# A change to a kernel

A Trainium2 kernel in raw Bass. Each change is traced through the code before it is run; then its result is given, and at the end why.

## The inputs

From the reference program:

~~~python
D_MODEL = 1024
BATCH = 1
SEQ = 256
DEPTH = 2
N_MIXERS = 2
N_HEADS = 8
HEAD_DIM = D_MODEL // N_HEADS
DIFF_HALF = HEAD_DIM // 2
MOBA_BLOCK = 256
MOBA_TOPK = 3
Q_BLOCK = 128
D_FF = -(-8 * D_MODEL // (3 * 256)) * 256
N_BUCKETS = 32
MAX_EXACT = N_BUCKETS // 2
MAX_DISTANCE = 2048
N_MOBA_LAYERS = (DEPTH + 1) // 2
N_DIFF_LAYERS = DEPTH // 2
RMS_EPS = 1e-6
NEG_INF = -1e30
DEPTH_2 = 1
D_MIX = D_MODEL
D_POOL = D_MIX // 2
D_LRU = D_MIX - D_POOL
POOL_WINDOWS = (2, 4, 8, 16)
N_POOL_GROUPS = len(POOL_WINDOWS)
POOL_GROUP_WIDTH = D_POOL // N_POOL_GROUPS
LRU_HEADS = 8
LRU_BLOCK = D_LRU // LRU_HEADS
CONV_WIDTH = 4
LRU_C = 8.0
D_FF_2 = 4 * D_MODEL
PLE_DIM = 256
D_IN_PROJ = D_POOL + D_LRU + D_LRU
_drawn_inputs = setup_inputs
def setup_inputs(seed=0):
    out = dict(first_inputs(seed))
    for name, value in second_inputs(seed + 1).items():
        if name != "x":
            out[name + "_2"] = value
    return out
def setup_inputs(seed=0):
    import zlib
    import numpy as np
    out = dict(_drawn_inputs(seed))
    spreads = {}
    factors = {'pool_b_2': 8.0,
     'pool_scale_2': 3.873,
     'conv_b_2': 8.0,
     'gate_a_b_2': 64.0,
     'gate_x_b_2': 64.0,
     'norm_ple_g_2': 36.693,
     'b_ple_gate_2': 200.0}
    for name, (base, spread) in spreads.items():
        noise = np.random.default_rng([zlib.crc32(name.encode()), seed]).standard_normal(out[name].shape)
        drawn = base * np.exp(spread * noise) if base else spread * noise
        out[name] = __import__('jax').numpy.asarray(drawn.astype(out[name].dtype))
    for name, factor in factors.items():
        out[name] = (out[name] * factor).astype(out[name].dtype)
    return out
~~~

## The kernel

This version passes the check below. Parts that the changes do not touch are left out, as marked.

~~~python
import math
from contextlib import ExitStack
import numpy as np
import concourse.bass as bass
from concourse import mybir
F32 = mybir.dt.float32
F32R = mybir.dt.float32r
BF16 = mybir.dt.bfloat16
ACT = mybir.ActivationFunctionType
ALU = mybir.AluOpType
AX_X = mybir.AxisListType.X
P = 128
D = 1024
KT = D // P
S = 256
ST = S // P
HALF_D = D // 2
DEPTH = 2
HEADS = 8
HD = D // HEADS
HALF = HD // 2
# ... lines 22 to 34 left out
LRU_BLOCK = 64
# ... lines 36 to 42 left out
FF_CHUNKS = D_FF // 256
# ... lines 44 to 54 left out
SH_A, SC_A, G_A, SH_F, SC_F, G_F = range(6)
# ... lines 56 to 58 left out
MISC = 3
FF_ACC = [4, 5, 6, 7]
OP_ACC = [[0, 1, 4, 7], [1, 2, 4, 7]]
FF_FIRST = [acc[0:2] for acc in OP_ACC]
# ... lines 63 to 65 left out
QK_TOKENS, QK_TURNED = [4, 5], [6, 7]
LRU_TOKENS, LRU_TURNED, RSTD_BANK = [2, 3], [4, 5], 6
UP_TOKENS, UP_TURNED = [0, 3], [1, 0]
# ... lines 69 to 79 stand in the diff
R_NORM, R_MIX, R_MLP, R_PLE, R_CONV_W, R_CONV_B, R_GA_B, R_GX_B, R_L, R_POOL_B, R_POOL_S = (
    0, 64, 72, 80, 88, 104, 108, 112, 116, 120, 124)
N_VECTORS = 11
N_LATE = 6
LRUC_STEPS = 17
FIRST_TWO = (SC_A, SH_A)
ADA = [(0, FIRST_TWO[m // 4], m % 4, (m + 1) % 3, m // 4) for m in range(8)]
ADA += [(0, G_A + c3, kp, c3, c3) for kp in range(4) for c3 in range(3)]
ADA += [(l, g, kp, j % 3, SLOT_COLS if l else SLOT_GF) for j, (l, g, kp) in enumerate(
    [(l, g, kp) for i, later in enumerate(FFN_MODS)
     for l, g, kp in [(1, later, kp) for kp in range(4)] + [(0, G_F, i)]] + [(0, G_F, 3)])]
ADA += [(1, g, kp, (kp + 1) % 2, slot) for g, slot in ((G_A, SLOT_GA), (SC_F, SLOT_COLS), (G_F, SLOT_GF)) for kp in range(4)]
# ... lines 92 to 98 stand in the diff
    return sum(ADA[i][3] == ADA[m][3] for i in range(FIRST_MODS, m + 1))
def ada_last(m):
    return max(i for i in range(m) if ADA[i][3] == ADA[m][3])
TWO_LOADS = [first + h for first in (FFN[0], ATTN[1], FFN[1]) for h in range(2)]
class Slab:
    def __init__(self, first):
        self.first = first
    def __add__(self, k):
        return Slab(self.first + k)
    @property
    def raw_place(self):
        return self.first % RAW
    @property
    def loads(self):
        return sum(2 if i in TWO_LOADS else 1 for i in range(self.raw_place, self.first + 1, RAW))
    @property
    def place(self):
        return self.first % RING
    @property
    def bank(self):
        return self.first % 3
    def plus(self, k):
        return self.first + k
# ... lines 122 to 137 left out
def build(nc, x, c, rel_bias, ada_w, ada_b, norm_g, moba_w_qkv, moba_w_o, diff_w_qkv, diff_w_o, diff_lambda,
# ... lines 139 to 141 left out
    V, A, T, G = nc.vector, nc.scalar, nc.tensor, nc.gpsimd
# ... lines 143 to 145 left out
    with ExitStack() as ctx:
# ... lines 147 to 156 left out
        yg = sb("yg", [P, ST, D])
        grow = sb("grow", [P, D])
        h_hi = sb("h_hi", [P, KT, S], F32R)
        h_lo = sb("h_lo", [P, KT, S], F32R)
# ... lines 161 to 167 left out
        bias = sb("bias", [P, HEADS, S])
# ... lines 169 to 172 left out
        ident = sb("ident", [P, P])
        ones = sb("ones", [P, P])
        ones_r = sb("ones_r", [P, P], F32R)
        zeros = sb("zeros", [P, 512], BF16)
        diag = sb("diag", [P, ST, P])
        c_act = sb("c_act", [P, KT])
        mods = sb("mods", [P, 12, KT])
        gain = sb("gain", [P, 4, KT])
# ... lines 181 to 209 left out
        def hidden_parts(chunk):
            at = slice(4 + 2 * (chunk - 1), 6 + 2 * (chunk - 1))
# ... lines 212 to 228 left out
        mult = gate_r
# ... lines 230 to 237 left out
        up = yg[:].rearrange("p a b -> p (a b)")[:, 0:CT * (PADW + S)].rearrange("p (t s) -> p t s", t=CT)
# ... lines 239 to 241 left out
        bias_row = yg[:, 0]
        ps = ctx.enter_context(nc.psum_tensor("ps", [P, 8, 512], F32))
        def half(c):
            return slice(c * HALF_D, (c + 1) * HALF_D)
        def tokens(t):
# ... lines 247 to 252 stand in the diff
        slab_hi, slab_lo, slab_done = sem("slab_hi"), sem("slab_lo"), sem("slab_done")
        front_hi, front_lo = sem("front_hi"), sem("front_lo")
        first_mods = [sem(f"first_mods_{i}") for i in range(FIRST_MODS)]
        ada_loaded = [sem(f"ada_loaded_{i}") for i in range(ADA_RING)]
        ada_acc, ada_reduced, mod_ready, gain_ready = (
            sem(n) for n in ("ada_acc", "ada_reduced", "mod_ready", "gain_ready"))
# ... lines 259 to 273 left out
        xs_ready, diag_ready, turned, t_ready, t_act_ready, hi_ready, h_ready = (
            sem(n) for n in ("xs_ready", "diag_ready", "turned", "t_ready", "t_act_ready", "hi_ready", "h_ready"))
# ... lines 276 to 282 left out
        pt_done, pt_ready, pv_done, o_hi_ready, o_ready = (
            sem(n) for n in ("pt_done", "pt_ready", "pv_done", "o_hi_ready", "o_ready"))
# ... lines 285 to 311 left out
        def wait_acc(engine, a, t, c, slab):
            if t == 1 and c == 1:
                engine.wait_ge(slab_done, slab + 1)
# ... lines 315 to 327 left out
        def on_all(v, at):
            return bass.AP(v.tensor, at, [[0, P], [1, D]])
        block = ctx.enter_context(nc.Block())
        @block.sync
        def _(sp):
            def load(n, src, parts):
# ... lines 334 to 343 stand in the diff
                for g in range(2):
                    src = w.rearrange("(h k p) n -> p h k n", p=P, k=4)[:, h, :, g * second:g * second + 256]
                    sp.dma_start(as_halves(raw[:, n.raw_place])[:, :, g * 256:(g + 1) * 256], src)                        .then_inc(slab_loaded[n.raw_place], 16)
            sp.dma_start(rowsA[0:ROW_C, :], ada_b.rearrange("l (t p) -> (l t) p", p=P)).then_inc(rowsA_loaded, 16)
            sp.dma_start(rowsA[ROW_C:ROW_C + KT, :], row_tiles(c[0])).then_inc(rowsA_loaded, 16)
            sp.dma_start(rowsA[ROW_SUBLN:ROWS_A, :], diff_subln_g).then_inc(rowsA_loaded, 16)
            sp.dma_start(rel_rows[:], rel_bias).then_inc(rel_loaded, 16)
            def first_mod(m):
                if m == 6:
                    sp.wait_ge(ada_acc, summed(1))
                sp.dma_start(first_mod_place(m), rows(ada_w[0][:, ds(ADA[m][1] * D, D)], ADA[m][2])).then_inc(first_mods[m], 16)
            first_mod(0)
            first_mod(1)
            sp.dma_start(xt[:], x[0].rearrange("(t p) d -> p t d", p=P)).then_inc(x_loaded, 16)
# ... lines 358 to 371 left out
            for r, n, src in vectors:
                sp.dma_start(rowsB[r:r + n, :], src).then_inc(rows_loaded, 16)
# ... lines 374 to 396 left out
            sp.wait_ge(diag_zero, 1)
            late = [(p_in, p_2[0, 0].rearrange("(t p) d -> p t d", p=P)),
                    (small_w[:, 2], pool_w_2[0].rearrange("g c d -> c g d"))]
            for g, w in enumerate((gate_a_w_2, gate_x_w_2)):
                for hh in range(2):
                    at = slice(hh * LRU_BLOCK, (hh + 1) * LRU_BLOCK)
                    late.append((small_w[at, g, :, at], w[0].rearrange("(t h) i j -> h i t j", h=2)[hh]))
            assert len(late) == N_LATE
            for dst, src in late:
                sp.dma_start(dst, src).then_inc(late_loaded, 16)
# ... lines 407 to 423 left out
            sp.wait_ge(mix_ready, 2)
            sp.dma_start(grow[:], on_all(norm_final_g_2, 0)).then_inc(final_row_loaded, 16)
            sp.dma_start(brow, on_all(b_ple_gate_2, 0)).then_inc(brow_loaded, 16)
# ... lines 427 to 431 left out
            for n, (t, hc) in enumerate(BY_TILE):
                sp.wait_ge(out_ready, n + 1)
                sp.dma_start(out[0, t * P:(t + 1) * P, half(hc)], out_tok[:, t, half(hc)]).then_inc(stored, 16)
            sp.wait_ge(stored, 16 * 4)
        @block.gpsimd
        def _(pool):
            def load_ada(m):
# ... lines 439 to 441 left out
                pool.wait_ge(ada_acc, summed(max(ada_last(m) + 1, min(m - 2, FIRST_MODS))))
                pool.dma_start(ada_place(place), rows(ada_w[l][:, ds(g * D, D)], kp)).then_inc(ada_loaded[place], 16)
            def load_gate_rows(b):
                l, k, g = b // 2, 1 + 2 * (b % 2), (G_A, G_F)[b % 2]
                pool.wait_ge(h_ready, 4 * (b + 1))
                pool.wait_ge(ada_acc, summed(ADA_GA if b else ADA_LATER))
# ... lines 448 to 451 left out
            G.memset(ident[:], 0.0).then_inc(ident_step, 1)
# ... lines 453 to 465 left out
            pool.wait_ge(ada_acc, summed(FIRST_MODS))
            pool.dma_start(bias[:], bass.AP(line_dram.tensor, 0, [[1, P], [LINE, HEADS], [1, S]])).then_inc(bias_loaded, 16)
# ... lines 468 to 470 left out
            for m in range(FIRST_MODS, len(ADA)):
                if m == FIRST_MODS + 2:
                    pool.wait_ge(h_ready, 4)
                elif m == ADA_LATER + 2:
                    pool.wait_ge(h_ready, 8)
# ... lines 476 to 482 left out
        def _(pe):
            def three(out_ap, hi_s, lo_s, hi_m, lo_m, start, stop):
                T.matmul(out_ap, hi_s, hi_m, start=start, stop=False, skip_group_check=True)
                T.matmul(out_ap, hi_s, lo_m, start=False, stop=False, skip_group_check=True)
                return T.matmul(out_ap, lo_s, hi_m, start=False, stop=stop, skip_group_check=True)
            def col_slab(n, bank=None, meanwhile=None, z=None):
# ... lines 489 to 511 stand in the diff
                        cs = slice(o * P, o * P + P)
                        last = three(ps[:, bank, o * S:(o + 1) * S], wh[:, k, cs], wl[:, k, cs],
                                     h_hi[:, k], h_lo[:, k], k == 0 and o == 0, k == KT - 1)
                    if meanwhile and k == 2:
                        meanwhile()
                last.then_inc(slab_done, 1)
# ... lines 518 to 551 stand in the diff
                for k in range(KT):
                    if k == KT // 2:
                        pe.wait_ge(slab_lo, n.plus(1))
                    for t in range(ST):
                        last = three(ps[:, n.bank, t * 256:(t + 1) * 256], h_hi[:, k, tokens(t)],
                                     h_lo[:, k, tokens(t)], wh[:, k], wl[:, k], k == 0 and t == 0, k == KT - 1)
                    if meanwhile and k in meanwhile:
                        meanwhile[k]()
                last.then_inc(slab_done, 1)
            def row_part(n, banks, parts, t, c, first, stop):
                hi, lo = parts
                wh, wl = as_rows(w_hi[:, n.place]), as_rows(w_lo[:, n.place])
                for k in range(2):
                    if (t, c) == (0, 0):
                        pe.wait_ge((front_lo, slab_lo)[k], n.plus(1))
                    last = three(ps[:, banks[2 * t + c]], hi[:, k, tokens(t)], lo[:, k, tokens(t)],
# ... lines 568 to 582 stand in the diff
                        last = row_part(n, banks, parts, t, c, False, False)
                        if t == 1 and c == 1:
                            last.then_inc(slab_done, 1)
                        if meanwhile and (t, 0, c) == at:
                            meanwhile()
# ... lines 588 to 595 left out
                last.then_inc(slab_done, 1)
            def reduce_mods(bank, slots):
                for s, slot in enumerate(slots):
                    for t in range(KT):
                        last = T.matmul(ps[:, bank, s * KT + t:s * KT + t + 1], ada_sum[:, slot, t * P:(t + 1) * P],
                                        ones[:, 0:1], start=True, stop=True)
                last.then_inc(ada_reduced, 1)
            def spread_row(banks, b):
                pe.wait_ge(gate_lo_ready, 2 * b + 2)
                for c in range(2):
                    hi, lo = gate_split(b, c)
# ... lines 607 to 620 stand in the diff
                    fs = slice((4 * c + f) * P, (4 * c + f + 1) * P)
                    last = T.transpose(ps[:, TURN[z][2 * t + c], f * P:(f + 1) * P], xt[:, t, fs], ident[:])
                last.then_inc(turned, 1)
# ... lines 624 to 630 stand in the diff
            def turn_raw(z, t):
                for c in range(2):
                    pe.wait_ge(x_ready, 4 * (z - 1) + 2 * t + c + 1)
# ... lines 634 to 643 left out
            T.transpose(ps[:, 0, 0:ROWS_A], rowsA[0:ROWS_A, :], ident[0:ROWS_A, 0:ROWS_A]).then_inc(tab_turned, 1)
# ... lines 645 to 651 left out
            def direct(bank, m, ks, first):
                pe.wait_ge(first_mods[m], 16)
                for k in ks:
# ... lines 655 to 661 stand in the diff
                for t in range(KT):
# ... lines 663 to 670 stand in the diff
            for t, c in BY_HALF:
# ... lines 672 to 681 stand in the diff
                units = 1 + l
                def turn_probs(pairs, banks):
                    pe.wait_ge(p_ready, pairs)
                    for hh in range(2):
                        u, b = hh * units, banks[hh]
                        T.transpose(ps[:, b, 0:P], prob[:, u, S:S + P], ident[:])
                        T.transpose(ps[:, b, P:2 * P], prob[:, u, 0:P], ident[:])
                        last = T.transpose(ps[:, b, 2 * P:3 * P], prob[:, u, P:2 * P], ident[:])
                    last.then_inc(pt_done, 1)
                def attend(pairs):
                    pe.wait_ge(qkv_out, pairs * 3)
                    v = qkv[:, 2]
                    pe.wait_ge(pt_ready, pairs)
                    if l:
                        pe.wait_ge(o_ready, pairs - 1)
                    for hh in range(2):
                        hs = slice(hh * HD, hh * HD + HD)
                        if l == 0:
                            T.matmul(ps[:, MISC, hh * S:(hh + 1) * S], v[:, 0, hs], pt[:, hh, 0:S],
                                     start=True, stop=False, skip_group_check=True)
                            last = T.matmul(ps[:, MISC, hh * S + P:(hh + 1) * S], v[:, 1, hs], pt[:, hh, S:S + P],
                                            start=False, stop=True, skip_group_check=True)
                        else:
                            early, late = (ps[:, MISC, hh * S + t * P:hh * S + (t + 1) * P] for t in range(ST))
                            T.matmul(early, pt[:, hh, 0:P], v[:, 0, hs], start=True, stop=True, skip_group_check=True)
                            T.matmul(late, pt[:, hh, P:2 * P], v[:, 0, hs], start=True, stop=False,
                                     skip_group_check=True)
                            last = T.matmul(late, pt[:, hh, 2 * P:3 * P], v[:, 1, hs], start=False, stop=True,
                                            skip_group_check=True)
                    last.then_inc(pv_done, 1)
# ... lines 712 to 755 left out
                n = Slab(OPROJ[l])
                def heads(j):
                    return o_hi[:, 2 * j:2 * j + 2], o_lo[:, 2 * j:2 * j + 2]
# ... lines 759 to 770 stand in the diff
                    reduce_mods(2, (1, 2))
                else:
                    reduce_mods(0, (SLOT_COLS,))
                    turn_heads(PAIRS)
# ... lines 775 to 780 stand in the diff
                    last = T.matmul(to, ada_lo[:, ts], ones_r[:, 0:2], start=False, stop=True, skip_group_check=True)
                    if t == KT - 1:
                        last.then_inc(ada_reduced, 1)
                def down(n, chunks, parts, meanwhile=None):
                    pe.wait_ge(hid_lo_ready, chunks)
                    row_slab(n, FF_ACC, hidden_parts(parts), chunks == base + 1, meanwhile)
# ... lines 787 to 790 left out
                base = FF_CHUNKS * l
# ... lines 792 to 795 left out
                pe.wait_ge(hid_ready, base + 1)
# ... lines 797 to 803 left out
                for chunk in range(2, FF_CHUNKS - 1):
                    n = Slab(FFN[l] + 3 * chunk - 1)
                    gate_up(n, base + chunk)
                    if chunk == FF_CHUNKS - 2:
                        pe.wait_ge(mod_ready, 7)
                        spread_row((FF_FREE[l], MISC), 2 * l + 1)
                    turns = l == 0 and chunk in TURN_CHUNKS
                    if turns:
# ... lines 812 to 818 stand in the diff
                pe.wait_ge(hid_lo_ready, base + chunk)
                row_last_two(n + 2, FF_ACC, hidden_parts((chunk - 1) % 2), hidden_parts(chunk % 2),
                             lambda: pe.wait_ge(hid_lo_ready, base + chunk + 1),
# ... lines 822 to 883 left out
            for t, c in BY_TILE:
                last = row_part(n, PROJ_BANKS, (o_hi[:, 0:2], o_lo[:, 0:2]), t, c, True, True)
                last.then_inc(slab_done if (t, c) == (1, 1) else acc_done, 1)
            turn_raw(6, 0)
            turn_raw(6, 1)
            def gate_part(n, j, t):
                wh, wl = as_halves(w_hi[:, n.place]), as_halves(w_lo[:, n.place])
                for k in range(4):
                    if t == 0 and k % 2 == 0:
                        pe.wait_ge((front_lo, slab_lo)[k // 2], n.plus(1))
# ... lines 894 to 899 left out
            pe.wait_ge(h_ready, 4 * 6 + 1)
            gate_part(n, 0, 0)
            pe.wait_ge(h_ready, 4 * 6 + 3)
            gate_part(n, 0, 1).then_inc(slab_done, 1)
            pe.wait_ge(h_ready, 4 * 6 + 4)
            gate_part(n + 1, 1, 0).then_inc(gate_done, 1)
            gate_part(n + 1, 1, 1).then_inc(slab_done, 1)
# ... lines 907 to 909 left out
            gate_part(n + 2, 2, 1).then_inc(slab_done, 1)
            gate_part(n + 3, 3, 1).then_inc(slab_done, 1)
        @block.scalar
        def _(act):
            def split_hi(n):
# ... lines 915 to 917 left out
                if n.first >= RING:
                    act.wait_ge(slab_done, n.plus(1 - RING))
                A.activation(w_hi[:, n.place, FRONT], raw[:, n.raw_place, FRONT], ACT.Copy).then_inc(front_hi, 1)
                A.activation(w_hi[:, n.place, BACK], raw[:, n.raw_place, BACK], ACT.Copy).then_inc(slab_hi, 1)
            def y_square(b, a, banks, slab, t, c):
                wait_acc(act, a, t, c, slab)
                if 4 * b + 2 * t + c > 1:
                    act.wait_ge(ysq_done, 4 * b + 2 * t + c - 1)
                A.activation(junk[c], ps[:, banks[2 * t + c]], ACT.Square, accum_out=ssy[:, b, t, c:c + 1])\
                    .then_inc(ysq_done, 1)
            def y_root(b, t):
                act.wait_ge(y_var, 2 * b + t + 1)
                act.wait_ge(ysq_done, 4 * b + 2 * t + 2)
                A.activation(rmsy[:, b, t:t + 1], ssy[:, b, t, 1:2], ACT.Sqrt, bias=vary[:, b, t:t + 1],
                             scale=1.0 / D).then_inc(y_rms, 1)
            def x_square(z, t, c):
# ... lines 934 to 939 left out
                else:
                    left, of = h_part(h_lo, t, c), xt[:, t, half(c)].rearrange("p (f s) -> p f s", f=4)
                A.activation(left, of, ACT.Square, accum_out=ssx[:, z, t, c:c + 1]).then_inc(xsq_done, 1)
            def x_root(z, t):
                act.wait_ge(x_var, 2 * z + t + 1)
                act.wait_ge(xsq_done, 4 * z + 2 * t + 2)
# ... lines 946 to 960 stand in the diff
            def gate_hi(b):
                act.wait_ge(ada_acc, summed(GATE_PART[b] + 1))
                if b == 1:
                    act.wait_ge(ada_reduced, 7)
                elif b == 3:
                    act.wait_ge(slab_done, OPROJ[1] + KT // 2)
                for c in range(2):
                    A.activation(gate_split(b, c)[0], ada_sum[:, ADA[GATE_PART[b]][4], half(c)], ACT.Copy)\
                        .then_inc(gate_hi_ready, 1)
            def y_squares(b, a, banks, slab, t):
                for c in range(2):
                    y_square(b, a, banks, slab, t, c)
                y_root(b, t)
# ... lines 974 to 977 left out
            def post_norm(b, a, banks, slab, gains, gains_done, shift):
                z = b + 1
# ... lines 980 to 994 stand in the diff
                else:
                    act.wait_ge(slab_done, n.plus(2))
                A.activation(junk[t], ps[:, banks[t]], ACT.Copy).then_inc(tok_ready, 1)
            act.wait_ge(tab_ready, 1)
            A.activation(c_act[:], tabA[:, ROW_C:ROW_C + KT], ACT.Silu).then_inc(c_ready, 1)
            act.wait_ge(const_ready, 3)
            A.activation(ones_r[:], ones[:], ACT.Copy)
# ... lines 1002 to 1018 left out
            for l in range(DEPTH):
                units = 1 + l
                def exps(pairs):
                    act.wait_ge(s_negmax, pairs)
                    for u in range(2 * units):
                        A.activation(prob[:, u, 0:S], prob[:, u, 0:S], ACT.Exp, bias=maxes[:, 0, u:u + 1],
                                     accum_out=sums[:, 0, u:u + 1])
                        last = A.activation(prob[:, u, S:S + P], prob[:, u, S:S + P], ACT.Exp,
                                            bias=maxes[:, 1, u:u + 1], accum_out=sums[:, 1, u:u + 1])
                    last.then_inc(s_exp, 1)
                def copy_turned(pairs, banks):
                    act.wait_ge(pt_done, pairs)
                    both = slice(banks[0], banks[1] + 1, banks[1] - banks[0])
                    A.activation(pt[:].rearrange("p h (b s) -> p h b s", b=3),
                                 ps[:, both, 0:LINE].rearrange("p h (b s) -> p h b s", b=3)[:, :, :, ::-1], ACT.Copy)\
                        .then_inc(pt_ready, 1)
                def heads_out(pairs, j, at):
                    act.wait_ge(pv_done, pairs)
                    if l == 0:
                        A.activation(o_hi[:, at], ps[:, MISC], ACT.Copy).then_inc(o_hi_ready, 1)
# ... lines 1039 to 1046 left out
                def heads_hi(j, at):
                    act.wait_ge(head_turned, j)
                    A.activation(o_hi[:, at], ps[:, MISC], ACT.Copy, scale=subln[:, 0:1]).then_inc(o_hi_ready, 1)
                def queries_out(banked):
                    A.activation(qkv[:, 0].rearrange("p h (t s) -> p (h t) s", t=ST),
                                 banked.rearrange("p (u s) -> p u s", u=2 * ST)[:, :, ::-1], ACT.Copy,
                                 scale=(HALF if l else HD) ** -0.5).then_inc(qkv_out, 1)
                def values_out(n):
                    act.wait_ge(slab_done, n.plus(1))
                    A.activation(qkv[:, 2], ps[:, n.bank], ACT.Copy).then_inc(qkv_out, 1)
# ... lines 1057 to 1124 left out
                base = FF_CHUNKS * l
# ... lines 1126 to 1188 left out
            for t in range(CT):
                A.activation(xb[:, t], ul[:, t, 0:S], ACT.Identity, bias=tabB[:, R_CONV_B + t:R_CONV_B + t + 1],
                             scale=tabB[:, R_CONV_W + t:R_CONV_W + t + 1]).then_inc(conv_first, 1)
# ... lines 1192 to 1213 left out
            for t in range(CT):
                last = A.activation(pool_d[:, t], ps[:, 4 + t // 2, (t % 2) * S:(t % 2) * S + S], ACT.Identity,
                                    bias=pool_bs[:, t:t + 1], scale=tabB[:, R_POOL_S + t:R_POOL_S + t + 1])
# ... lines 1217 to 1299 left out
            for t in range(ST):
                act.wait_ge(xsq_done, 4 * 7 + 3 + t)
                A.activation(rmsx[:, 7, t:t + 1], ssx[:, 7, t, 1:2], ACT.Sqrt, bias=varx[:, 7, t:t + 1],
                             scale=1.0 / D).then_inc(x_rms, 1)
        @block.vector
        def _(dve):
# ... lines 1306 to 1311 left out
            def back(n):
                if n.first >= N_SLABS:
                    return
                dve.wait_ge(slab_hi, n.plus(1))
                V.tensor_tensor(w_lo[:, n.place, BACK], raw[:, n.raw_place, BACK],
                                w_hi[:, n.place, BACK].bitcast(F32), ALU.subtract).then_inc(slab_lo, 1)
# ... lines 1318 to 1320 left out
            def ada(m):
                _, _, kp, place, slot = ADA[m]
                if m < FIRST_MODS:
                    buffer = first_mod_place(m)
                    dve.wait_ge(first_mods[m], 16)
                else:
                    buffer = ada_place(place)
                    dve.wait_ge(ada_loaded[place], 16 * ada_turn(m))
                for k in range(2):
                    if (m, k) in BY_TENSOR:
                        continue
                    scalar = c_act[:, 2 * kp + k:2 * kp + k + 1]
                    if kp == 0 and k == 0:
                        V.tensor_scalar(ada_sum[:, slot], buffer[:, k], scalar, None, ALU.mult).then_inc(ada_acc, 1)
                    else:
                        dve.wait_ge(ada_acc, summed(m, k))
                        V.scalar_tensor_tensor(out=ada_sum[:, slot], in0=buffer[:, k], scalar=scalar,
                                               in1=ada_sum[:, slot], op0=ALU.mult, op1=ALU.add)\
                            .then_inc(ada_acc, 1)
# ... lines 1340 to 1345 left out
            def mod(g, sums):
                V.tensor_tensor(mods[:, g], sums, tabA[:, g * KT:(g + 1) * KT], ALU.add).then_inc(mod_ready, 1)
            def gain_of(i, mods_done):
# ... lines 1349 to 1351 left out
                V.scalar_tensor_tensor(out=gain[:, i], in0=mods[:, g], scalar=1.0, in1=tabB[:, row:row + KT],
                                       op0=ALU.add, op1=ALU.mult).then_inc(gain_ready, 1)
# ... lines 1354 to 1374 left out
            def x_update(b, t):
                dve.wait_ge(y_rstd, 2 * b + t + 1)
                dve.wait_ge(y_gained, 4 * b + 2 * t + 2)
                for c in range(2):
                    V.scalar_tensor_tensor(out=xt[:, t, half(c)], in0=yg[:, t, half(c)], scalar=rsy[:, b, t:t + 1],
                                           in1=xt[:, t, half(c)], op0=ALU.mult, op1=ALU.add).then_inc(x_ready, 1)
            def x_inverse(z, t):
                dve.wait_ge(xsq_done, 4 * z + 2 * t + 1)
                V.tensor_scalar(varx[:, z, t:t + 1], ssx[:, z, t, 0:1], 1.0 / D, EPS, ALU.mult, ALU.add)\
# ... lines 1384 to 1387 left out
                for c in range(2):
                    V.tensor_scalar(yg[:, t, half(c)], xt[:, t, half(c)], rsx[:, z, t:t + 1], None, ALU.mult)\
# ... lines 1390 to 1399 stand in the diff
                g = tabB[:, row + 4 * c:row + 4 * c + 4].rearrange("p (f o) -> p f o", o=1).to_broadcast([P, 4, P])
                V.tensor_tensor(turned_tile(t, c), ps[:, TURN[z][2 * t + c]].rearrange("p (f s) -> p f s", f=4), g,
                                ALU.mult).then_inc(t_ready, 1)
            def lo_part(z, unit, t, c):
                dve.wait_ge(hi_ready, 4 * z + unit + 1)
                V.tensor_tensor(h_part(h_lo, t, c), turned_tile(t, c), h_part(h_hi, t, c).bitcast(F32),
# ... lines 1406 to 1413 stand in the diff
                y_gain(b, banks, 0, 0)
                y_gain(b, banks, 0, 1)
                y_inverse(b, 0)
                x_update(b, 0)
                x_inverse(z, 0)
                y_variance(b, 1)
# ... lines 1420 to 1432 stand in the diff
                return ps[:, n.bank].rearrange("p (o s) -> p o s", o=2)
            V.memset(ones[:], 1.0).then_inc(const_ready, 1)
            V.memset(zeros[:], 0.0).then_inc(const_ready, 1)
# ... lines 1436 to 1441 left out
            for m in range(4):
                ada(m)
            dve.wait_ge(ident_step, 2)
            for t in range(ST):
                x_inverse(0, t)
            ada(4)
            dve.wait_ge(ada_reduced, 1)
            mod(SC_A, ps[:, 0, 0:KT])
            ada(6)
            dve.wait_ge(tab_turned, 2)
            V.tensor_copy(tabB[:], ps[:, 2, 0:P]).then_inc(tab_ready, 1)
            ada(7)
            dve.wait_ge(tab_ready, 2)
            gain_of(0, 1)
            front(Slab(0))
            dve.wait_ge(ada_reduced, 2)
            mod(SH_A, ps[:, 1, 0:KT])
# ... lines 1459 to 1468 stand in the diff
            def lambda_sum():
                dve.wait_ge(lam_exp, 1)
                V.tensor_tensor(lam_s[:, 0:1], lam_s[:, 3:4], lam_s[:, 2:3], ALU.subtract).then_inc(lam_step, 1)
                dve.wait_ge(lam_step, 3)
                V.tensor_scalar(neg_lam[:], lam_s[:, 0:1], -LAMBDA_INIT, None, ALU.add).then_inc(lam_step, 1)
# ... lines 1474 to 1495 left out
            for l in range(DEPTH):
# ... lines 1497 to 1631 left out
                base = FF_CHUNKS * l
# ... lines 1633 to 1938 left out
~~~

## The check

Each version is built for the chip and then run in the instruction-level simulator with its race detector on. The run must end, and the outputs must be finite and agree with the reference within bounds. A version can fail by a data race, a semaphore race, a deadlock, NaN or inf, wrong values, a read of memory that it has not written, or a refusal by the build. The simulator fills memory that was never written with NaN and refuses most reads of bytes that still belong to an earlier tile.

## Change 1, to the kernel above

~~~diff
--- before.py
+++ after.py
@@ -69,11 +69,9 @@
 PROJ_BANKS = [0, 1, 2, 3]
 GATE_BANKS = [0, 1, 2, 3]
 TURN = [[4, 5, 6, 7], [2, 3, 5, 6], [0, 1, 2, 3], [0, 3, 5, 6], [0, 1, 4, 5], [1, 2, 4, 5], [4, 5, 6, 7]]
-WARM = {1: 1, 2: 4, 3: 2}
 BY_TILE = [(0, 0), (0, 1), (1, 0), (1, 1)]
 BY_HALF = [(0, 0), (1, 0), (0, 1), (1, 1)]
-Z_NEED = {0: (2, 4)}
-T_BASE = [0, 2, 4, 6, 8, 12, 16]
+T_BASE = [0, 2, 6, 10, 14, 18, 22]
 ROW_C = 6 * DEPTH * KT
 ROW_SUBLN = ROW_C + KT
 ROWS_A = ROW_SUBLN + 1
@@ -92,7 +90,7 @@
 FIRST_MODS = 8
 TURN_CHUNKS = (3, 5, 8)
 ADA_LATER, ADA_GA, ADA_SCF, ADA_GF = 20, 36, 40, 44
-BY_TENSOR = ((5, 0), (5, 1), (7, 1))
+BY_TENSOR = ((5, 1), (7, 1))
 def summed(m, k=0):
     return 2 * m + k - sum(block < (m, k) for block in BY_TENSOR)
 def ada_turn(m):
@@ -247,6 +245,9 @@
             return slice(t * P, (t + 1) * P)
         def turned_tile(t, c):
             return yg[:, t, half(c)].rearrange("p (f s) -> p f s", f=4)
+        def turned_to(z, t, f):
+            bank, at = (TURN[z][f // 2], f % 2) if 0 < z < 4 else (TURN[z][2 * t + f // 4], f % 4)
+            return ps[:, bank, at * P:(at + 1) * P]
         def h_part(h, t, c):
             return h[:, 4 * c:4 * c + 4, tokens(t)]
         slab_loaded = [sem(f"slab_loaded_{i}") for i in range(RAW)]
@@ -334,10 +335,9 @@
                 if n.first >= RAW:
                     sp.wait_ge(slab_lo, n.plus(1 - RAW))
                 else:
+                    sp.wait_ge(ada_acc, summed(n.first + 4))
                     if n.first + 3 == BY_TENSOR[0][0]:
                         sp.wait_ge(direct_done, 1)
-                    else:
-                        sp.wait_ge(ada_acc, summed(n.first + 4))
                 sp.dma_start(parts(raw[:, n.raw_place]), src).then_inc(slab_loaded[n.raw_place], 16)
             def load_two(n, w, h, second):
                 sp.wait_ge(slab_lo, n.plus(1 - RAW))
@@ -489,23 +489,26 @@
                 pe.wait_ge(front_lo, n.plus(1))
                 wh, wl = as_cols(w_hi[:, n.place]), as_cols(w_lo[:, n.place])
                 bank = n.bank if bank is None else bank
-                first = 0
                 if z is not None:
-                    first = 4
-                    pe.wait_ge(hi_ready, 4 * z + Z_NEED[z][0])
-                    for o in range(2):
-                        to, cs = ps[:, bank, o * S:(o + 1) * S], slice(o * P, o * P + P)
-                        for k in range(4):
-                            T.matmul(to, wh[:, k, cs], h_hi[:, k], start=k == 0 and o == 0, stop=False,
-                                     skip_group_check=True)
-                            T.matmul(to, wl[:, k, cs], h_hi[:, k], start=False, stop=False, skip_group_check=True)
-                    pe.wait_ge(h_ready, 4 * z + Z_NEED[z][0])
-                    for o in range(2):
-                        to, cs = ps[:, bank, o * S:(o + 1) * S], slice(o * P, o * P + P)
-                        for k in range(4):
-                            T.matmul(to, wh[:, k, cs], h_lo[:, k], start=False, stop=False, skip_group_check=True)
-                    pe.wait_ge(h_ready, 4 * z + Z_NEED[z][1])
-                for k in range(first, KT):
+                    for c in range(2):
+                        pe.wait_ge(hi_ready, 4 * z + 2 * c + 2)
+                        if c:
+                            pe.wait_ge(slab_lo, n.plus(1))
+                        for o in range(2):
+                            to, cs = ps[:, bank, o * S:(o + 1) * S], slice(o * P, o * P + P)
+                            for k in range(4 * c, 4 * c + 4):
+                                T.matmul(to, wh[:, k, cs], h_hi[:, k], start=k == 0 and o == 0, stop=False,
+                                         skip_group_check=True)
+                                T.matmul(to, wl[:, k, cs], h_hi[:, k], start=False, stop=False, skip_group_check=True)
+                        pe.wait_ge(h_ready, 4 * z + 2 * c + 2)
+                        for o in range(2):
+                            to, cs = ps[:, bank, o * S:(o + 1) * S], slice(o * P, o * P + P)
+                            for k in range(4 * c, 4 * c + 4):
+                                last = T.matmul(to, wh[:, k, cs], h_lo[:, k], start=False, stop=k == KT - 1,
+                                                skip_group_check=True)
+                    last.then_inc(slab_done, 1)
+                    return
+                for k in range(KT):
                     if k == KT // 2:
                         pe.wait_ge(slab_lo, n.plus(1))
                     for o in range(2):
@@ -518,34 +521,27 @@
             def first_two(n, z, banks, turn_second):
                 for t in range(ST):
                     for s in range(2):
-                        if t == 0:
-                            pe.wait_ge(front_lo, n.plus(s + 1))
                         wh, wl = as_halves(w_hi[:, (n + s).place]), as_halves(w_lo[:, (n + s).place])
-                        if s == 0:
-                            pe.wait_ge(hi_ready, 4 * z + 2 * t + 1)
-                            for k in range(4):
-                                if (t, k) == (0, 2):
-                                    pe.wait_ge(slab_lo, n.plus(1))
-                                T.matmul(ps[:, banks[t]], h_hi[:, k, tokens(t)], wh[:, k], start=k == 0, stop=False,
-                                         skip_group_check=True)
-                                T.matmul(ps[:, banks[t]], h_hi[:, k, tokens(t)], wl[:, k], start=False, stop=False,
-                                         skip_group_check=True)
-                            pe.wait_ge(h_ready, 4 * z + 2 * t + 1)
-                            for k in range(4):
-                                last = T.matmul(ps[:, banks[t]], h_lo[:, k, tokens(t)], wh[:, k], start=False, stop=False,
-                                                skip_group_check=True)
-                        else:
-                            pe.wait_ge(h_ready, 4 * z + 2 * t + 2)
-                            for k in range(4):
-                                if (t, k) == (0, 2):
-                                    turn_second()
-                                    pe.wait_ge(slab_lo, n.plus(2))
-                                last = three(ps[:, banks[t]], h_hi[:, 4 + k, tokens(t)], h_lo[:, 4 + k, tokens(t)],
-                                             wh[:, k], wl[:, k], False, k == 3)
+                        pe.wait_ge(hi_ready, 4 * z + 2 * t + s + 1)
+                        for k in range(4):
+                            if t == 0 and k % 2 == 0:
+                                pe.wait_ge((front_lo, slab_lo)[k // 2], n.plus(s + 1))
+                            T.matmul(ps[:, banks[t]], h_hi[:, 4 * s + k, tokens(t)], wh[:, k], start=s == 0 and k == 0,
+                                     stop=False, skip_group_check=True)
+                            T.matmul(ps[:, banks[t]], h_hi[:, 4 * s + k, tokens(t)], wl[:, k], start=False, stop=False,
+                                     skip_group_check=True)
+                        if (t, s) == (0, 1) and z > 3:
+                            turn_second()
+                        pe.wait_ge(h_ready, 4 * z + 2 * t + s + 1)
+                        for k in range(4):
+                            last = T.matmul(ps[:, banks[t]], h_lo[:, 4 * s + k, tokens(t)], wh[:, k], start=False,
+                                            stop=s == 1 and k == 3, skip_group_check=True)
                         if t == 1:
                             last.then_inc(slab_done, 1)
                     if t == 0:
                         last.then_inc(first_done, 1)
+                        if z <= 3:
+                            turn_second()
             def v_slab(n, meanwhile=None):
                 pe.wait_ge(front_lo, n.plus(1))
                 wh, wl = as_cols(w_hi[:, n.place]), as_cols(w_lo[:, n.place])
@@ -568,15 +564,12 @@
                                  wh[:, k, half(c)], wl[:, k, half(c)], first and k == 0, stop and k == 1)
                 return last
             def row_slab(n, banks, parts, first, meanwhile=None):
-                for t, c in BY_TILE:
+                for quarter, (t, c) in enumerate(BY_TILE):
                     last = row_part(n, banks, parts, t, c, first, False)
-                    if meanwhile and (t, c) != (1, 1):
-                        meanwhile(2 * (2 * t + c))
-                        meanwhile(2 * (2 * t + c) + 1)
-                last.then_inc(slab_done, 1)
-                if meanwhile:
-                    meanwhile(6)
-                    meanwhile(7)
+                    if quarter == 3:
+                        last.then_inc(slab_done, 1)
+                    if meanwhile:
+                        meanwhile(quarter)
             def row_last_two(n, banks, parts, parts_next, wait_next, meanwhile=None, at=None):
                 for t in range(ST):
                     for c in range(2):
@@ -607,14 +600,13 @@
                     T.matmul(ps[:, banks[c]], ones_r[:], hi, start=True, stop=False, skip_group_check=True)
                     last = T.matmul(ps[:, banks[c]], ones_r[:], lo, start=False, stop=True, skip_group_check=True)
                 last.then_inc(ada_reduced, 1)
-            def keep_warm(bank, n):
+            def keep_warm(n):
                 for _ in range(n):
-                    T.matmul(ps[:, bank], zeros[:, 0:P], zeros[:], start=True, stop=True, skip_group_check=True)
+                    T.matmul(ps[:, MISC], zeros[:, 0:P], zeros[:], start=True, stop=True, skip_group_check=True)
             def turn_scaled(z, t, c):
                 pe.wait_ge(xs_ready, 4 * z + 2 * t + c + 1)
-                for f in range(4):
-                    fs = slice((4 * c + f) * P, (4 * c + f + 1) * P)
-                    last = T.transpose(ps[:, TURN[z][2 * t + c], f * P:(f + 1) * P], yg[:, t, fs], ident[:])
+                for f in range(4 * c, 4 * c + 4):
+                    last = T.transpose(turned_to(z, t, f), yg[:, t, f * P:(f + 1) * P], ident[:])
                 last.then_inc(turned, 1)
             def turn_plain(z, t, c):
                 for f in range(4):
@@ -624,7 +616,6 @@
             def turn_first(z):
                 for c in range(2):
                     turn_scaled(z, 0, c)
-                keep_warm(WARM[z], 8)
             def turn_second(z):
                 for c in range(2):
                     turn_scaled(z, 1, c)
@@ -655,7 +646,7 @@
                     at = 2 * ADA[m][2] + k
                     for t in range(KT):
                         last = T.matmul(ps[:, bank, t:t + 1], first_mod_place(m)[:, k, t * P:(t + 1) * P],
-                                        c_act[:, at:at + 1], start=first and k == 0 and t == 0, stop=False,
+                                        c_act[:, at:at + 1], start=first and t == 0, stop=False,
                                         skip_group_check=True)
                 last.then_inc(direct_done, 1)
             def direct_end(bank, slot):
@@ -663,8 +654,8 @@
                     last = T.matmul(ps[:, bank, t:t + 1], ada_sum[:, slot, t * P:(t + 1) * P], ones[:, 0:1],
                                     start=False, stop=t == KT - 1, skip_group_check=True)
                 last.then_inc(ada_reduced, 1)
-            pe.wait_ge(ada_acc, summed(3))
-            keep_warm(MISC, 8)
+            pe.wait_ge(ada_acc, summed(2))
+            keep_warm(26)
             pe.wait_ge(ada_acc, summed(4))
             reduce_mods(0, (0,))
             pe.wait_ge(xs_ready, 4)
@@ -672,10 +663,12 @@
                 turn_scaled(0, t, c)
             pe.wait_ge(rows_loaded, 16 * N_VECTORS)
             T.transpose(ps[:, 2, 0:P], rowsB, ident[:]).then_inc(tab_turned, 1)
-            direct(1, 5, range(2), True)
+            direct(1, 5, (1,), True)
+            keep_warm(10)
             direct(1, 7, (1,), False)
             pe.wait_ge(ada_acc, summed(8))
             direct_end(1, 1)
+            keep_warm(10)
             pe.wait_ge(mod_ready, 2)
             pe.wait_ge(tab_ready, 2)
             for l in range(DEPTH):
@@ -759,12 +752,15 @@
                 pe.wait_ge(s_biased, pairs)
                 pe.wait_ge(o_ready, PAIRS * l + 1)
                 row_slab(n, OP_ACC[l], heads(0), True)
-                turn_probs(pairs, (5, 6))
-                pe.wait_ge(pt_ready, pairs)
-                spread_row((5, 6), 2 * l)
-                attend(pairs)
+                def last_attention(quarter):
+                    if quarter == 1:
+                        turn_probs(pairs, (5, 6))
+                    elif quarter == 2:
+                        pe.wait_ge(pt_ready, pairs)
+                        spread_row((5, 6), 2 * l)
+                        attend(pairs)
                 pe.wait_ge(o_ready, PAIRS * l + 2)
-                row_slab(n + 1, OP_ACC[l], heads(1), False)
+                row_slab(n + 1, OP_ACC[l], heads(1), False, last_attention)
                 if l:
                     pe.wait_ge(ada_acc, summed(ADA_GF))
                 if l == 0:
@@ -775,6 +771,9 @@
                 pe.wait_ge(o_ready, PAIRS * l + 3)
                 row_last_two(n + 2, OP_ACC[l], heads(2), heads(3), lambda: pe.wait_ge(o_ready, PAIRS * l + 4))
                 turn_first(2 * l + 1)
+                def reduce_two(quarter):
+                    reduce_tile(2 * quarter)
+                    reduce_tile(2 * quarter + 1)
                 def reduce_tile(t):
                     ts, to = slice(t * P, (t + 1) * P), ps[:, MISC, 2 * t:2 * t + 2]
                     T.matmul(to, ada_hi[:, ts], ones_r[:, 0:2], start=True, stop=False, skip_group_check=True)
@@ -812,7 +811,7 @@
                         i = TURN_CHUNKS.index(chunk)
                         pe.wait_ge(ada_lo_ready, i + 1)
                         pe.wait_ge(mod_ready, i + 4)
-                    down(n + 2, base + chunk, (chunk - 1) % 2, reduce_tile if turns else None)
+                    down(n + 2, base + chunk, (chunk - 1) % 2, reduce_two if turns else None)
                 chunk = FF_CHUNKS - 1
                 n = Slab(FFN[l] + 3 * chunk - 1)
                 gate_up(n, base + chunk)
@@ -946,15 +945,21 @@
                 A.activation(rmsx[:, z, t:t + 1], ssx[:, z, t, 1:2], ACT.Sqrt, bias=varx[:, z, t:t + 1],
                              scale=1.0 / D).then_inc(x_rms, 1)
             def hi_part(z, unit, t, c):
-                act.wait_ge(t_ready, T_BASE[z] + (unit if z > 3 else unit // 2) + 1)
+                act.wait_ge(t_ready, T_BASE[z] + (unit if z else unit // 2) + 1)
                 A.activation(h_part(h_hi, t, c), turned_tile(t, c), ACT.Copy).then_inc(hi_ready, 1)
             def t_modulated(z, unit, t, c, gains, shift):
                 act.wait_ge(turned, 4 * z + unit + 1)
-                for f in range(4):
+                for f in range(2 if z else 0, 4):
                     k = 4 * c + f
-                    last = A.activation(turned_tile(t, c)[:, f], ps[:, TURN[z][2 * t + c], f * P:(f + 1) * P],
-                                        ACT.Identity, bias=mods[:, shift, k:k + 1], scale=gains[:, k:k + 1])
+                    last = A.activation(turned_tile(t, c)[:, f], turned_to(z, t, k), ACT.Identity,
+                                        bias=mods[:, shift, k:k + 1], scale=gains[:, k:k + 1])
                 last.then_inc(t_act_ready, 1)
+            def modulated(z, t, c, gains, shift):
+                unit = 2 * t + c
+                t_modulated(z, unit, t, c, gains, shift)
+                act.wait_ge(t_act_ready, 4 * z - 2 + unit + 1)
+                act.wait_ge(t_ready, T_BASE[z] + unit + 1)
+                A.activation(h_part(h_hi, t, c), turned_tile(t, c), ACT.Copy).then_inc(hi_ready, 1)
             def own_hi_part(count, t, c):
                 act.wait_ge(t_act_ready, count)
                 A.activation(h_part(h_hi, t, c), turned_tile(t, c), ACT.Copy).then_inc(hi_ready, 1)
@@ -980,15 +985,15 @@
                 A.preload_act_table(ACT.Sqrt)
                 y_squares(b, a, banks, slab, 0)
                 x_squares(z, 0)
-                y_squares(b, a, banks, slab, 1)
+                y_square(b, a, banks, slab, 1, 0)
+                y_square(b, a, banks, slab, 1, 1)
                 act.wait_ge(gain_ready, gains_done)
-                t_modulated(z, 1, 0, 1, gains, shift)
-                hi_part(z, 0, 0, 0)
-                own_hi_part(2 * z + 1, 0, 1)
+                modulated(z, 0, 0, gains, shift)
+                y_root(b, 1)
+                modulated(z, 0, 1, gains, shift)
                 x_squares(z, 1)
-                t_modulated(z, 3, 1, 1, gains, shift)
-                hi_part(z, 2, 1, 0)
-                own_hi_part(2 * z + 2, 1, 1)
+                modulated(z, 1, 0, gains, shift)
+                modulated(z, 1, 1, gains, shift)
             def tokens_out(n, banks, t):
                 if t == 0:
                     act.wait_ge(first_done, 2)
@@ -1390,10 +1395,10 @@
                         .then_inc(xs_ready, 1)
             def t_modulated(z, unit, t, c, gains, shift):
                 dve.wait_ge(turned, 4 * z + unit + 1)
-                for f in range(4):
+                for f in range(2 if z else 4):
                     k = 4 * c + f
-                    last = V.tensor_scalar(turned_tile(t, c)[:, f], ps[:, TURN[z][2 * t + c], f * P:(f + 1) * P],
-                                           gains[:, k:k + 1], mods[:, shift, k:k + 1], ALU.mult, ALU.add)
+                    last = V.tensor_scalar(turned_tile(t, c)[:, f], turned_to(z, t, k), gains[:, k:k + 1],
+                                           mods[:, shift, k:k + 1], ALU.mult, ALU.add)
                 last.then_inc(t_ready, 1)
             def t_plain(z, unit, t, c, row):
                 dve.wait_ge(turned, 4 * z + unit + 1)
@@ -1406,8 +1411,8 @@
                                 ALU.subtract).then_inc(h_ready, 1)
             def post_norm(b, banks, gains, gains_done, shift):
                 z = b + 1
-                def turned_part(t):
-                    t_modulated(z, 2 * t, t, 0, gains, shift)
+                def turned_part(unit):
+                    t_modulated(z, unit, *BY_TILE[unit], gains, shift)
                 def low_part(unit):
                     lo_part(z, unit, *BY_TILE[unit])
                 y_variance(b, 0)
@@ -1420,13 +1425,15 @@
                 y_gain(b, banks, 1, 0)
                 dve.wait_ge(gain_ready, gains_done)
                 turned_part(0)
+                turned_part(1)
                 y_gain(b, banks, 1, 1)
+                low_part(0)
                 y_inverse(b, 1)
-                low_part(0)
                 x_update(b, 1)
                 low_part(1)
                 x_inverse(z, 1)
-                turned_part(1)
+                turned_part(2)
+                turned_part(3)
                 low_part(2)
                 low_part(3)
             def bank(n):
@@ -1459,10 +1466,10 @@
             dve.wait_ge(gain_ready, 1)
             dve.wait_ge(mod_ready, 2)
             t_modulated(0, 0, 0, 0, gain[:, 0], SH_A)
-            back(Slab(0))
+            t_modulated(0, 2, 0, 1, gain[:, 0], SH_A)
             lo_part(0, 0, 0, 0)
             lo_part(0, 1, 1, 0)
-            t_modulated(0, 2, 0, 1, gain[:, 0], SH_A)
+            back(Slab(0))
             lo_part(0, 2, 0, 1)
             lo_part(0, 3, 1, 1)
             split_lo(Slab(1))
~~~

### Trace

1. The hunks, in order.
- Constants: `WARM` and `Z_NEED` go; `T_BASE` becomes `[0, 2, 6, 10, 14, 18, 22]`.
- `BY_TENSOR` loses block (5, 0). `summed`, and every `ada_acc` threshold built on it past block (5, 0), moves.
- New `turned_to`: banks of `TURN[z]`, layout independent of t for z = 1..3.
- Sync load: raw slabs below RAW always wait on `ada_acc`, and one also on `direct_done`.
- `col_slab` with z: two halves on `hi_ready`, `slab_lo`, `h_ready`.
- `first_two`: hi products first, `turn_second` moved.
- `row_slab`: one `meanwhile` per quarter.
- `keep_warm`: always bank MISC. `turn_scaled` uses `turned_to`. `turn_first` loses its warm matmuls.
- `direct`: the start flag no longer tests k. Warm counts change, and `direct(1, 5, (1,), True)`.
- Last attention and `reduce_two` are passed as callbacks.
- Scalar and Vector `t_modulated` share each unit for z > 0; `post_norm` is reordered on both; `back(Slab(0))` moves.

2. `T_BASE`. Vector raises `t_ready` twice for z = 0 (units 0 and 2), now four times for z = 1, 2 and 3. Bases 0, 2, 6, 10, 14 follow. Steps of 4 after that match the old 8, 12, 16. `hi_part` at z = 0 waits for `unit // 2 + 1`, which is 1 and 2. On Scalar, `4 * z - 2 + unit + 1` gives 3 for z = 1 unit 0, after the two increments of z = 0, and 7 for z = 2 after six. The counts agree.

3. Does `turn_second` overwrite transposes of t = 0 still being read, since for z = 1 both t use banks 2, 3, 5, 6, columns 0..255? It waits for `xs_ready` 4z + 3. Vector raises that in `x_inverse(z, 1)`, after `low_part(1)`, which waits for `hi_ready` 4z + 2. That increment comes from `modulated(z, 0, 1)`, after `t_act_ready` and `t_ready` for unit 1, so both readers are finished. Closed by `dve.wait_ge(hi_ready, 4 * z + unit + 1)`.

4. Do Scalar and Vector read one bank together? For c = 0, Vector takes f = 0, 1 from `TURN[z][0]` and Scalar f = 2, 3 from `TURN[z][1]`; c = 1 uses `TURN[z][2]` and `TURN[z][3]`. The Trainium skill's PSUM page makes the bank and quadrant the unit of collision, and these are different banks. For banks 5 and 6, holding the spread gate row before z = 1, the c = 1 transposes wait for `xs_ready` 4z + 2. That follows `x_update`, which waits for `y_gained`. The body of `y_gain` and the evacuation of the gate row are left out, so that link is not decided here.

5. `post_norm` order. Vector: `turned_part(0)` and `(1)` need only `turn_first`; `low_part(0)` needs `modulated(z, 0, 0)`; `y_inverse(b, 1)` needs `y_root(b, 1)`, which Scalar issues right after that. Scalar's next unit needs `t_ready` base + 2, already issued. No cycle appears inside the printed bodies. `first_two` now waits for `slab_lo` n + 2 before `turn_second`, where the old code turned first. The Vector `back` call for that slab is in left-out lines, so this stays open.

6. `BY_TENSOR = ((5, 1), (7, 1))`. Who now adds block (5, 0)? `ADA[5]` is `(0, SH_A, 1, 0, 1)`: kp 1, slot 1. The tensor engine does `direct(1, 5, (1,), True)`, k = 1 only. Block k = 0 therefore belongs to Vector's `ada(5)`, through `scalar_tensor_tensor` into `ada_sum[:, 1]`.

The Vector start-up prints as `for m in range(4): ada(m)`, the wait on `ident_step`, two `x_inverse`, `ada(4)`, `dve.wait_ge(ada_reduced, 1)`, `mod(SC_A, ...)`, `ada(6)`, `dve.wait_ge(tab_turned, 2)`, the copy, `ada(7)`. Nothing is left out between these lines and no hunk touches them. The offsets agree: the `post_norm` hunk ends 7 lines longer, and the next starts at -1459 +1466. There is no `ada(5)` there.

7. Values of `ada_acc`. m = 0..3 run both blocks: 8 increments. `ada(4)` adds 2, making 10. The tensor engine waits for `summed(4)` = 8 and runs `reduce_mods(0, (0,))`, so `ada_reduced` reaches 1 and Vector passes into `ada(6)`.

In `ada(6)`, kp = 2 and k = 0, so the branch taken is `dve.wait_ge(ada_acc, summed(m, k))`. `summed(6, 0)` = 12 + 0 minus the blocks below (6, 0). Only (5, 1) is below, so the threshold is 11. In the old code (5, 0) and (5, 1) were both below, giving 10, which was met. Now the semaphore stands at 10.

8. Can another increment supply the eleventh? The printed `.then_inc(ada_acc, 1)` are the two inside `ada`, on Vector, in program order behind this wait. `direct` raises `direct_done`, and `direct_end` and `reduce_mods` raise `ada_reduced`. Could an `ada(5)` sit in left-out lines 1436 to 1441? It would precede `for m in range(4)`, and its k = 0 block would wait for `summed(5, 0)` = 10 with no increments yet issued, which also never ends. After `ada(6)` it could not help either, since Vector is stopped there. The wait is unsatisfiable.

9. Others stop with it. The slab load with `n.first` = 2 waits for `summed(6)` = 11. The tensor engine, after `direct(1, 7, (1,), False)`, waits for `summed(8)` = 16 - 2 = 14. The gpsimd queue waits for `summed(FIRST_MODS)`, also 14, before loading `bias`. None of these raises `ada_acc`.

10. Anything failing before that? `keep_warm(26)` writes MISC, bank 3, from `zeros`, whose memset precedes the `ada` work on Vector; `summed(2)` = 4 is met. TURN[0] uses banks 4..7, and `reduce_mods` and `direct` use 0 and 1. The new start flag, `first and t == 0`, clears bank 1 once, as ks is (1,); the later `direct(1, 7, ...)` passes False. `first_mod(6)` waits for `summed(1)` = 2, met. No earlier fault shows in the printed lines.

11. Remaining places. `row_slab` with `reduce_two` covers tiles 0..7 over four quarters. `last_attention` runs at quarters 1 and 2 on banks 5, 6 and MISC, apart from `OP_ACC`. `col_slab` with z = 0 waits for `hi_ready` and `h_ready` at 2 and 4, and for `slab_lo` 1. Vector now runs `back(Slab(0))` after `lo_part` of units 0 and 1, which need only `hi_ready` 1 and 2, so no cycle is added.

12. Weighing. The certain fault is the missing `ada(5)`: block (5, 0) moved to Vector in the count, but no call performs it, and Vector blocks at 10 against 11 on every schedule. The wrong sum in slot 1 would be the next symptom but is never reached. The open ordering on `slab_lo` comes later and is only possible. The forecast is a hang in start-up.

Verdict before the run: it deadlocks (chance of passing: 3 in 100).

### Result

The version deadlocked.

~~~text
DeadlockException: Deadlock detected!
simulate(): machine quiescent with 43 timeline(s) still parked — deadlock:
  core 0 I-435: parked on SemWait { wait: SyncWait { sync_type: semaphore, id: 119, ant_name: Some("ada_acc"), wait_mode: sem_ge_imm, wait_value: Some(14), wait_reg: None }, receive_overhead_ns: 8 }
  core 0 I-655: parked on SemWait { wait: SyncWait { sync_type: semaphore, id: 119, ant_name: Some("ada_acc"), wait_mode: sem_ge_imm, wait_value: Some(14), wait_reg: None }, receive_overhead_ns: 29 }
  core 0 I-7006: parked on SemWait { wait: SyncWait { sync_type: semaphore, id: 122, ant_name: Some("gain_ready"), wait_mode: sem_ge_imm, wait_value: Some(1), wait_reg: None }, receive_overhead_ns: 4 }
  core 0 I-82: parked on SemWait { wait: SyncWait { sync_type: semaphore, id: 119, ant_name: Some("ada_acc"), wait_mode: sem_ge_imm, wait_value: Some(11), wait_reg: None }, receive_overhead_ns: 0 }
[cut]
~~~

## Trying a fix

Steps 6 to 8 found this: I-82 is parked on `ada_acc` at 11, the threshold of `ada(6)`, while only 10 increments exist; both waits for 14 are `summed(8)`. The repair must supply Vector's block (5, 0), best between `ada(4)` and the wait on `ada_reduced`.

~~~diff
--- before.py
+++ after.py
@@ -1453,4 +1453,5 @@
                 x_inverse(0, t)
             ada(4)
+            ada(5)
             dve.wait_ge(ada_reduced, 1)
             mod(SC_A, ps[:, 0, 0:KT])
~~~

`ada(5)` waits for `summed(5, 0)` = 10, adds block (5, 0) to slot 1 and skips (5, 1). Then `ada(6)` meets 11 and 12 and `ada(7)` meets 13, for a total of 14. The slab load waits for 11 and for `direct_done`, so it cannot overwrite the buffer early. The new risk is the wait for `first_mods[5]`, whose load is likely in left-out lines. The `slab_lo` order in `first_two` remains a possible hidden hang. Chance of passing: 86 in 100.

The patched version passed the check.

The pass confirms that the missing Vector call was the fault; the `slab_lo` order in `first_two`, feared in the forecast, caused no hang here. The patched version was not run on a chip. The patch cures the fault: it supplies the sum term and its count, and gives up nothing of the change. The sentence before the patch ties I-82 to `ada(6)`, but `sp.wait_ge(ada_acc, summed(n.first + 4))` also gives 11 for the slab with `n.first` = 2. The low number and the sync program standing first in the code suggest that I-82 is this slab load, and that Vector's own wait is in the part of the message marked as cut. Both waits lack the same increment, so the cause does not change. The place of mod 5's load is a guess at left-out lines.

## Why change 1 failed

The deciding rule comes from the code: a `wait_ge` threshold must not exceed the increments that can be issued without passing that wait. Before the change `BY_TENSOR` subtracted both blocks of m = 5, and `direct(1, 5, range(2), True)` summed both on TensorE, so Vector needed no call. A chip would be harmed too, since the Trainium skill's page on debugging hangs lists unsatisfiable semaphore waits as a cause; not run there.

The trace in hindsight. The forecast of the trace was right. Steps 6 to 8 decided it, and they hold; step 9's thresholds match the message.

Step 4 rested on the left-out body of `y_gain` and the gate row's evacuation, and step 5 on the left-out `back` calls. The deadlock comes before both, but the patched version keeps those orders and passed, which settles them for the simulator. The wrong sum in slot 1 that step 12 ranks second does not arise in the patched version.

To carry over. When a change moves one block of a sum from one engine to another by editing a table that also sets semaphore thresholds, check that the receiving engine has a call that handles the block, and count its increments up to the next wait.
